# A change to a kernel

A Trainium2 kernel in Tile for eight cores. Each change is traced through the code before it is run; then its result is given, and at the end why.

## The inputs

From the reference program:

~~~python
D_MODEL = 1024
BATCH = 1
SEQ = 256
DEPTH = 2
HEAD_DIM = D_MODEL // 8
DILATED_CONFIGS = ((128, 1), (512, 4), (2048, 16))
N_GROUPS = len(DILATED_CONFIGS)
N_SLOT_HEADS = 4
N_ATTN_HEADS = N_GROUPS * N_SLOT_HEADS
QKV_WIDTH = 3 * N_ATTN_HEADS * HEAD_DIM
ATTN_WIDTH = N_SLOT_HEADS * HEAD_DIM
N_MEM = 256
N_MEM_HEADS = 4
MEM_WIDTH = N_MEM_HEADS * HEAD_DIM
N_FOURIER_GROUPS = 4
FOURIER_GROUP_DIM = HEAD_DIM
FOURIER_WIDTH = N_FOURIER_GROUPS * FOURIER_GROUP_DIM
MIX_WIDTH = ATTN_WIDTH + MEM_WIDTH
D_FF = ((8 * D_MODEL // 3 + 255) // 256) * 256
N_EXPERTS = 8
TOP_K = 2
D_FF_EXPERT = 7 * D_MODEL // 2
ALPHA = (2.0 * DEPTH) ** 0.25
BETA = (8.0 * DEPTH) ** -0.25
LN_EPS = 1e-5
NEG_INF = -1e30
N_EVEN = (DEPTH + 1) // 2
N_ODD = DEPTH // 2
kernel_name = "hybrid_dilated_fourier_memory_moe_encoder"
~~~

The reference program's inputs, by name, type and shape, before any split over the cores:

~~~text
x: bfloat16 [1, 256, 1024]
mem: bfloat16 [1, 256, 1024]
a_w_in: bfloat16 [1, 1024, 5120]
a_w_mem_kv: bfloat16 [1, 1024, 1024]
a_w_out: bfloat16 [1, 1024, 1024]
a_ln1_g: bfloat16 [1, 1024]
a_ln1_b: bfloat16 [1, 1024]
a_ffn_gate: bfloat16 [1, 1024, 2816]
a_ffn_up: bfloat16 [1, 1024, 2816]
a_ffn_down: bfloat16 [1, 2816, 1024]
a_ln2_g: bfloat16 [1, 1024]
a_ln2_b: bfloat16 [1, 1024]
b_w_in: bfloat16 [1, 1024, 1024]
b_fourier_g: bfloat16 [1, 4, 128]
b_w_mem_kv: bfloat16 [1, 1024, 1024]
b_w_out: bfloat16 [1, 1024, 1024]
b_ln1_g: bfloat16 [1, 1024]
b_ln1_b: bfloat16 [1, 1024]
b_router_w: bfloat16 [1, 1024, 8]
b_router_b: bfloat16 [1, 8]
b_moe_gate: bfloat16 [1, 8, 1024, 3584]
b_moe_up: bfloat16 [1, 8, 1024, 3584]
b_moe_down: bfloat16 [1, 8, 3584, 1024]
b_ln2_g: bfloat16 [1, 1024]
b_ln2_b: bfloat16 [1, 1024]
~~~

## The kernel

This version passes the check below. Parts that the changes do not touch are left out, as marked.

~~~python
import numpy as np
import concourse.bass as bass
from concourse import mybir
F32 = mybir.dt.float32
BF = mybir.dt.bfloat16
I32 = mybir.dt.int32
ALU = mybir.AluOpType
AF = mybir.ActivationFunctionType
AX = mybir.AxisListType
GROUPS = [list(range(8))]
ALL = ("core_a", "core_b", "hbm")
ALPHA = float(4.0 ** 0.25)
EPS = 1e-5
BIG = 1e34
def input_shard_spec():
    return {
        "a_ffn_gate": (None, None, ALL),
        "a_ffn_up": (None, None, ALL),
        "a_ffn_down": (None, ALL, None),
        "b_moe_gate": (None, ALL, None, None),
        "b_moe_up": (None, ALL, None, None),
        "b_moe_down": (None, ALL, None, None),
    }
def _bf16(a):
    import ml_dtypes
    return np.ascontiguousarray(a).astype(ml_dtypes.bfloat16)
def _constants():
    p = np.arange(128)
    ident = np.eye(128, dtype=np.float32)
    u = np.zeros((128, 2, 257), np.float32)
    for t in range(2):
        u[:, t, :256] = (t * 128 + p)[:, None] < np.arange(256)[None, :]
        u[:, t, 256] = 1.0
    iota_f = np.broadcast_to(np.arange(256, dtype=np.float32), (128, 256))
    ang = 2 * np.pi * np.outer(p, p) / 128
    cd = np.cos(ang) / np.sqrt(128.0)
    nsd = -np.sin(ang) / np.sqrt(128.0)
    common = np.concatenate([ident, u.reshape(128, 514), iota_f, cd, nsd], axis=1)
    dil = ((64, 1), (64, 4), (64, 16))
    q = np.arange(256)
    core_b = np.zeros((8, 128, 1024), np.float32)
    core_f = np.zeros((8, 128, 152), np.float32)
    slopes = np.exp2(-(np.arange(1, 13, dtype=np.float32) * np.float32(8.0 / 12)))
    for c in range(8):
        if c < 6:
            g, a = c // 2, c % 2
            side, d = dil[g]
            diff = q[None, :] - q[:, None]
            ok = (diff % d == 0) & (np.abs(diff) <= side * d)
            dm = np.where(ok, np.abs(diff), BIG)
            for h in range(2):
                sl = -slopes[g * 4 + 2 * a + h]
                hi = np.float32(_bf16(np.array([sl]))[0])
                core_f[c, :, h] = hi
                core_f[c, :, 20 + h] = sl - hi
            rel = [a, 2 + a, 4 + a]
        else:
            dm = np.zeros((256, 256))
            rel = [c]
        core_b[c, :, 0:512] = dm.reshape(2, 128, 256).transpose(1, 0, 2).reshape(128, 512)
        half = c // 4
        s = np.arange(256)
        sp = half * 128 + p
        ang = 2 * np.pi * np.outer(s, sp) / 256
        cs = np.concatenate([np.cos(ang), np.sin(ang)], axis=1) / 16.0
        core_b[c, :, 512:1024] = cs.reshape(2, 128, 256).transpose(1, 0, 2).reshape(128, 512)
        core_f[c, :, 2:10] = -1e30
        for r in rel:
            core_f[c, :, 2 + r] = 0.0
        core_f[c, 0:8, 10:18] = np.eye(8)
        core_f[c, c, 18] = 1.0
        core_f[c, :, 22] = p
        core_f[c, :, 23] = p + 128
        core_f[c, :, 24:152] = ident * ALPHA
    dist = np.concatenate([_bf16(core_b[:, :, 0:512]), core_f.view(_bf16(ident).dtype)], axis=2)
    return _bf16(common), np.ascontiguousarray(dist), _bf16(core_b[:, :, 512:1024])
def kernel(tc, ins, outs):
    nc = tc.nc
    common_np, dist_np, dft_np = _constants()
    cst_common = nc.inline_tensor(common_np, name="cst_common")
    cst_dist = nc.inline_tensor(dist_np, name="cst_dist")
    cst_dft = nc.inline_tensor(dft_np, name="cst_dft")
    V, A, P, S, G = nc.vector, nc.scalar, nc.tensor, nc.sync, nc.gpsimd
    from contextlib import ExitStack
    with ExitStack() as es:
        ET = mybir.EngineType
        es.enter_context(tc.manual_schedule(engines={ET.SP, ET.Activation, ET.PE, ET.DVE}))
        keep = es.enter_context(tc.sbuf_pool(name="keep", bufs=1))
        psp = es.enter_context(tc.psum_pool(name="psp", bufs=4))
        def pbig(dt=F32):
            return psp.tile([128, 512 if dt == F32 else 1024], dt, tag="big", name="pbig")
        def ph(dt=F32):
            return psp.tile([128, 512 if dt == F32 else 1024], dt, tag="h", name="ph", bufs=3)
        warm_bank = [psp.tile([128, 512], F32, tag="w", name="warm", bufs=1)]
        zb = keep.tile([128, 512], BF, name="zb")
        V.memset(zb[:], 0.0)
        def warm(n):
            for _ in range(n):
                P.matmul(warm_bank[0][:], lhsT=zb[:, 0:128], rhs=zb[:], start=True, stop=True)
        cmn = keep.tile([128, 1154], BF, name="cmn")
        cb = keep.tile([128, 512 + 304], BF, name="cb")
        cft = keep.tile([128, 512], BF, name="cft")
        cf = cb[:, 512:816].bitcast(F32)
        ident = cmn[:, 0:128]
        cd = cmn[:, 898:1026]
        nsd = cmn[:, 1026:1154]
        iota_f = cmn[:, 642:898]
        alphaI = cf[:, 24:152]
        BLK, XO = 24576, 6 * 24576 + 16384
        arena = es.enter_context(tc.sbuf_pool(name="arena", bufs=1))
        cur = {}
        def at(region, shape, dt, name):
            n = int(np.prod(shape[1:])) * (2 if dt == BF else 4)
            o = cur.get(region, region)
            cur[region] = o + (n + 31) // 32 * 32
            return arena.tile(shape, dt, name=name, offset=o)
        wg = [arena.tile([128, 8, 512], BF, name=f"wg{j}", offset=j * BLK) for j in range(4)]
        wu = [arena.tile([128, 8, 512], BF, name=f"wu{j}", offset=j * BLK + 8192) for j in range(4)]
        wd = [arena.tile([128, 4, 1024], BF, name=f"wd{j}", offset=j * BLK + 16384) for j in range(4)]
        R4, R5, R6, RX = 4 * BLK, 5 * BLK, 6 * BLK, XO + 8192
        xr = at(R4, [128, 2, 1024], BF, "xr")
        mr = at(R4, [128, 2, 1024], BF, "mr")
# ... lines 123 to 132 left out
        S.dma_start(out=xr[:, 0, :], in_=xin[:, 0, :])
        S.dma_start(out=cmn[:, 0:128], in_=cst_common[:, 0:128])
        S.dma_start(out=xr[:, 1, :], in_=xin[:, 1, :])
        S.dma_start(out=mr[:], in_=ins["mem"][0].rearrange("(t p) d -> p t d", p=128))
# ... lines 137 to 142 left out
        gb = keep.tile([128, 72], F32, name="gb")
        ones = keep.tile([128, 128], F32, name="ones")
        xres = keep.tile([128, 8, 32], F32, name="xres")
        k2T = keep.tile([128, 256], BF, name="k2T")
        v2 = keep.tile([128, 2, 128], BF, name="v2")
        w2in = at(XO, [128, 8, 256], BF, "w2in")
        w2out = at(XO, [128, 2, 1024], BF, "w2out")
        rw = keep.tile([128, 8, 8], BF, name="rw")
        rwf = keep.tile([128, 8, 8], F32, name="rwf")
        src = keep.tile([128, 8, 8, 32], BF, name="src")
        recv = keep.tile([128, 8, 256], BF, name="recv")
        every = keep.tile([128, 8, 256], BF, name="every")
        lgx = keep.tile([8, 8, 32], F32, name="lgx")
        lgs = keep.tile([8, 32], F32, name="lgs")
        lgc = keep.tile([8, 1], F32, name="lgc")
        pay = keep.tile([128, 256], BF, name="pay")
        zt = keep.tile([128, 8, 32], F32, name="zt")
        sq = keep.tile([128, 8, 32], F32, name="sq")
        st = keep.tile([128, 64], F32, name="st")
        ms = keep.tile([128, 64], F32, name="ms")
        tm = keep.tile([128, 64], F32, name="tm")
        onesb = keep.tile([128, 128], BF, name="onesb")
        epsc = keep.tile([128, 1], F32, name="epsc")
        SYNC = mybir.DependencyInfo(mybir.DependencyClass.Sync, mybir.DependencyReason.DATA)
        queue = []
        def pump(us, after):
            while queue and us > 0.3:
                us -= queue[0][0]
                for d in queue.pop(0)[1]():
                    if after is not None:
                        tc.add_manual_dep(d.ins, after.ins.name, SYNC, reason="pace")
        def rsqrt(o, i):
            A.activation(out=o, in_=i, func=AF.Ln, bias=epsc[:, 0:1], scale=1.0)
            return A.activation(out=o, in_=o, func=AF.Exp, scale=-0.5)
        def table(silu):
            A.preload_act_table_set("silu_and_others" if silu else "natural_log_exp_and_others")
        table(False)
        def copy(eng, o, i):
            return A.activation(out=o, in_=i, func=AF.Copy) if eng is A else V.tensor_copy(o, i)
        def a2a():
            with tc.collective(replica_groups=GROUPS, shared_outs=[recv[:]], sems=1) as cc:
                (sem,) = cc.sems
                inc = cc.remote_dma_broadcast_einops(
                    recv[:], src[:].rearrange("p s b t -> p s (b t)"), remote_sem=sem,
                    rearrange="R p S f -> S p R f")
                cc.wait_inc(sem, inc, acquire=[recv[:]])
        def ag(dst, s, pat="R p f -> S p R f"):
            with tc.collective(replica_groups=GROUPS, shared_outs=[dst], sems=1) as cc:
                (sem,) = cc.sems
                inc = cc.remote_dma_broadcast_einops(dst, s, remote_sem=sem, repeat=pat)
                cc.wait_inc(sem, inc, acquire=[dst])
        def agx(extra=False):
            dst = every[:].rearrange("p b (r t) -> p b r t", r=8)
            with tc.collective(replica_groups=GROUPS, shared_outs=[every[:], lgx[:]] if extra else [every[:]],
                               sems=2 if extra else 1) as cc:
                if extra:
                    inc2 = cc.remote_dma_broadcast_einops(lgx[:], lgs[:], remote_sem=cc.sems[1],
                                                          repeat="R p f -> S p R f")
                inc = cc.remote_dma_broadcast_einops(dst, pay[:].rearrange("p (b t) -> p b t", b=8),
                                                     remote_sem=cc.sems[0], repeat="R p b t -> S p b R t")
                if extra:
                    cc.wait_inc(cc.sems[1], inc2, acquire=[lgx[:]])
                cc.wait_inc(cc.sems[0], inc, acquire=[every[:]])
        xflat = xres[:].rearrange("p b t -> p (b t)")
        def residual():
            ps = pbig()
            P.matmul(ps[:, 0:256], lhsT=alphaI, rhs=xflat, start=True, stop=False, skip_group_check=True)
            return ps
        def layernorm(ps, gi, bi, n=(0, 0, 0), router=False, last=False):
            for r in range(8):
                P.matmul(ps[:, 0:256], lhsT=ident, rhs=recv[:, r, :], start=False, stop=r == 7, skip_group_check=True)
            z = ps[:, 0:256].rearrange("p (b t) -> p b t", b=8)
            bt = lambda ap: ap.rearrange("p b t -> p t b")
            A.activation(out=sq[:].rearrange("p b t -> p (b t)"), in_=ps[:, 0:256], func=AF.Square)
            i = V.tensor_reduce(out=st[:, 0:32], in_=bt(z), axis=AX.X, op=ALU.add)
            pump(n[0], i)
            pm, pe = ph(), ph()
            P.matmul(pm[:, 0:32], lhsT=ones[:], rhs=st[:, 0:32], start=True, stop=True)
            i = V.tensor_reduce(out=st[:, 32:64], in_=bt(sq[:]), axis=AX.X, op=ALU.add)
            pump(n[1], i)
            warm(1)
            P.matmul(pe[:, 0:32], lhsT=ones[:], rhs=st[:, 32:64], start=True, stop=True)
            i = V.tensor_copy(ms[:, 0:32], pm[:, 0:32])
            pump(n[2], i)
            V.tensor_tensor(out=tm[:, 0:32], in0=ms[:, 0:32], in1=ms[:, 0:32], op=ALU.mult)
            V.tensor_tensor(out=tm[:, 32:64], in0=pe[:, 0:32], in1=tm[:, 0:32], op=ALU.subtract)
            rsqrt(tm[:, 0:32], tm[:, 32:64])
            bc = lambda ap: ap.unsqueeze(1).to_broadcast([128, 8, 32])
            bg = lambda ap: ap.unsqueeze(2).to_broadcast([128, 8, 32])
            V.tensor_tensor(out=zt[:], in0=z, in1=bc(ms[:, 0:32]), op=ALU.subtract)
            V.tensor_tensor(out=sq[:], in0=zt[:], in1=bg(gb[:, gi * 8:gi * 8 + 8]), op=ALU.mult)
            if router:
                psm = ph()
                for b in range(8):
                    P.matmul(psm[0:8, 32:64], lhsT=rwf[:, b, :], rhs=sq[:, b, :], start=b == 0, stop=b == 7)
                V.tensor_tensor(out=lgs[:], in0=psm[0:8, 32:64], in1=tm[0:8, 0:32], op=ALU.mult)
                V.tensor_scalar(out=lgs[:], in0=lgs[:], scalar1=lgc[:, 0:1], scalar2=None, op0=ALU.add)
            V.tensor_tensor(out=zt[:], in0=sq[:], in1=bc(tm[:, 0:32]), op=ALU.mult)
            i = V.tensor_tensor(out=pay[:].rearrange("p (b t) -> p b t", b=8), in0=zt[:],
                                in1=bg(gb[:, bi * 8:bi * 8 + 8]), op=ALU.add)
            if not last:
                V.tensor_tensor(out=xres[:], in0=zt[:], in1=bg(gb[:, bi * 8:bi * 8 + 8]), op=ALU.add)
            return i
        def evac_y(j, ps):
            return copy(V if j % 2 == 0 else A, src[:, :, 2 * j:2 * j + 2, :].rearrange("p s b t -> p b s t"),
                        ps[:].rearrange("p (b s t) -> p b s t", b=2, s=8))
        win = ins["a_w_in"][0].rearrange("(c p) f -> p c f", p=128)
        wmk = ins["a_w_mem_kv"][0].rearrange("(c p) f -> p c f", p=128)
        own = lambda t, lo, hi: t[bass.ds(pid, 1), :, lo:hi].rearrange("o p f -> (o p) f")
        def either(t, a, b, between):
            i1 = S.dma_start(out=t, in_=a, cond=pid < 6, bounds_check="skip_entire_dma")
            between()
            i2 = S.dma_start(out=t, in_=b, cond=pid >= 6, bounds_check="skip_entire_dma")
            tc.declare_no_dep(i2.ins, i1.ins, reason="only one of the two runs")
            return i1
        def reads(mm, load):
            tc.add_manual_dep(mm.ins, load.ins.name, SYNC, reason="either load")
        S.dma_start(out=wq[:], in_=win[:, :, bass.ds(pid * 256 + ismem * 3072, 256)])
        wk_a = either(wk[:], win[:, :, bass.ds(pid * 256 + 1536, 256)], wmk[:, :, bass.ds(par * 256, 256)],
                      lambda: S.dma_start(out=cb[:], in_=own(cst_dist, 0, 816)))
        wv_a = either(wv[:], win[:, :, bass.ds(pid * 256 + 3072, 256)], wmk[:, :, bass.ds(par * 256 + 512, 256)],
                      lambda: S.dma_start(out=wo[:], in_=ins["a_w_out"][
                          0, bass.ds(par * 256 + ismem * 512, 256), :].rearrange("(c p) d -> p c d", p=128)))
        V.memset(ones[:], 1.0 / 1024.0)
        V.memset(onesb[:], 1.0)
        V.memset(epsc[:], EPS)
        mg = ins["b_moe_gate"][0, 0].rearrange("(c p) f -> p c f", p=128)
        mu = ins["b_moe_up"][0, 0].rearrange("(c p) f -> p c f", p=128)
        md = ins["b_moe_down"][0, 0].rearrange("(c p) d -> p c d", p=128)
        wkv = ins["b_w_mem_kv"][0].rearrange("(c p) f -> p c f", p=128)
        w2i = ins["b_w_in"][0].rearrange("(c p) f -> p c f", p=128)
        def dma(out, in_, us):
            return us, lambda: [S.dma_start(out=out, in_=in_)]
        def pair(t, w, i):
            return [dma(t[:, c:c + 4, i * 128:(i + 1) * 128], w[:, c:c + 4, bass.ds(grp * 128 + i * 512, 128)], 0.75)
                    for c in (0, 4)]
        def halves(t, w):
            return [dma(t[:, c:c + 4, :], w[:, c:c + 4, :], 1.1) for c in (0, 4)]
        for i, k in enumerate(("a_ln1_g", "a_ln1_b", "a_ln2_g", "a_ln2_b", "b_ln1_g", "b_ln1_b", "b_ln2_g",
                               "b_ln2_b")):
            G.dma_start(out=gr[i * 8:(i + 1) * 8, :], in_=ins[k][0].rearrange("(b p) -> b p", p=128))
        G.dma_start(out=gr[64:65, 0:8], in_=ins["b_router_b"][:, :])
        G.dma_start(out=gr[65:66, :], in_=ins["b_fourier_g"][0, bass.ds(grp, 1), :])
        queue += halves(fg, ins["a_ffn_gate"][0].rearrange("(c p) f -> p c f", p=128))
        queue += halves(fu, ins["a_ffn_up"][0].rearrange("(c p) f -> p c f", p=128))
        queue += [dma(fd[:, i, :], ins["a_ffn_down"][0, i * 128:i * 128 + 128, :], 0.8) for i in range(2)]
        queue += [dma(fd[0:96, 2, :], ins["a_ffn_down"][0, 256:352, :], 0.6)] + pair(w2kv, wkv, 0) + pair(w2kv, wkv, 1)
        queue += [dma(cmn[:, 128:1154], cst_common[:, 128:1154], 0.8), dma(cft[:], own(cst_dft, 0, 512), 0.4)]
        queue += pair(w2in, w2i, 0) + pair(w2in, w2i, 1)
        queue += [dma(w2out[:, i, :], ins["b_w_out"][0, bass.ds(grp * 128 + i * 512, 128), :], 0.8) for i in range(2)]
        queue += [dma(rw[:], ins["b_router_w"][0].rearrange("(c p) e -> p c e", p=128), 0.45)]
        def block(j):
            q = []
            for t, w in ((wg, mg), (wu, mu)):
                for c in range(0, 8, 2):
                    q.append((0.8, lambda t=t, w=w, c=c: dma(t[j][:, c:c + 2, :], w[:, c:c + 2, j * 512:(j + 1) * 512], 0)[1]()))
            if j < 6:
                for i in range(4):
                    q.append((0.8, lambda i=i: dma(wd[j][:, i, :], md[:, j * 4 + i, :], 0)[1]()))
            return q
        for j in range(4):
            queue += block(j)
        pump(4.0, None)
        warm(8)
        xmT = at(R5, [128, 2, 8, 256], BF, "xmT")
        def transposed(i, r):
            for t in range(2):
                for k in range(2):
                    pt = pbig(BF)
                    for c in range(4):
                        P.transpose(pt[:, c * 128:(c + 1) * 128],
                                    r[:, t, (4 * k + c) * 128:(4 * k + c + 1) * 128], ident)
                    copy(A if k else V, xmT[:, i, 4 * k:4 * k + 4, t * 128:(t + 1) * 128],
                         pt[:, 0:512].rearrange("p (c f) -> p c f", c=4))
        transposed(0, xr)
        warm(2)
        transposed(1, mr)
        qT = at(R5, [128, 2, 256], BF, "qT")
        kT = at(R5, [128, 2, 256], BF, "kT")
        vv = at(R5, [128, 2, 256], BF, "vv")
        dg = at(R6, [128, 2, 2, 128], BF, "dg")
        pq = ph()
        for h in range(2):
            for c in range(8):
                P.matmul(pq[:, h * 256:(h + 1) * 256], lhsT=wq[:, c, h * 128:(h + 1) * 128],
                         rhs=xmT[:, 0, c, :], start=c == 0, stop=c == 7)
        A.activation(out=qT[:].rearrange("p h f -> p (h f)"), in_=pq[:], func=AF.Copy, scale=float(128 ** -0.5))
        for h in range(2):
            for i, c in ((0, h), (1, 20 + h)):
                V.tensor_scalar(out=dg[:, h, i, :], in0=ident, scalar1=cf[:, c:c + 1], scalar2=None, op0=ALU.mult)
        xkv = lambda c, lo, n: xmT[:, bass.ds(ismem, 1), c, lo:lo + n].rearrange("p o f -> p (o f)")
        for h in range(2):
            pk = ph()
# ... lines 336 to 348 left out
        for t in range(2):
# ... lines 350 to 356 left out
            for h in range(2):
                k = t * 2 + h
                last = A.activation(out=pr[:, t, h, :], in_=sc[t][:, h * 256:(h + 1) * 256], func=AF.Exp,
                                    bias=nm[:, k:k + 1], scale=1.0, accum_out=ml[:, 4 + k:5 + k])
        V.tensor_copy(xres[:], xmT[:, 0, :, bass.ds(pid * 32, 32)])
        pv = ph()
        for t in range(2):
            for c in range(8):
                reads(P.matmul(pv[:, t * 256:(t + 1) * 256], lhsT=xkv(c, t * 128, 128), rhs=wv[:, c, :],
                               start=c == 0, stop=c == 7), wv_a)
        copy(A, vv[:].rearrange("p t f -> p (t f)"), pv[:])
        mlx = at(R6, [128, 8, 8], F32, "mlx")
        pump(2.5, last)
        ag(mlx[:], ml[:])
        prT = at(R5, [128, 2, 2, 2, 128], BF, "prT")
        for t in range(2):
            pt = ph(BF)
            for h in range(2):
                for kc in range(2):
                    o = (h * 2 + kc) * 128
                    P.transpose(pt[:, o:o + 128], pr[:, t, h, kc * 128:(kc + 1) * 128], ident)
            copy(V, prT[:, t].rearrange("p h k q -> p (h k q)"), pt[:, 0:512])
        po = pbig()
        for t in range(2):
# ... lines 381 to 385 left out
        pt = ph(BF)
# ... lines 387 to 390 left out
        V.tensor_tensor(out=mm[:], in0=mlx[:, :, 0:4], in1=cf[:, 2:10].unsqueeze(2).to_broadcast([128, 8, 4]),
                        op=ALU.add)
        mx = at(R6, [128, 4], F32, "mx")
        V.tensor_reduce(out=mx[:], in_=mm[:].rearrange("p r k -> p k r"), axis=AX.X, op=ALU.max)
        ee = at(R6, [128, 9, 4], F32, "ee")
        V.tensor_tensor(out=ee[:, 0:8, :], in0=mm[:], in1=mx[:].unsqueeze(1).to_broadcast([128, 8, 4]),
                        op=ALU.subtract)
        V.tensor_tensor(out=ee[:, 8, :], in0=ml[:, 0:4], in1=mx[:], op=ALU.subtract)
        A.activation(out=ee[:].rearrange("p r k -> p (r k)"), in_=ee[:].rearrange("p r k -> p (r k)"), func=AF.Exp)
        V.tensor_tensor(out=mm[:], in0=ee[:, 0:8, :], in1=mlx[:, :, 4:8], op=ALU.mult)
        V.tensor_reduce(out=mx[:], in_=mm[:].rearrange("p r k -> p k r"), axis=AX.X, op=ALU.add)
        V.reciprocal(mx[:], mx[:])
        hw = at(R6, [128, 4], F32, "hw")
        last = V.tensor_tensor(out=hw[:], in0=ee[:, 8, :], in1=mx[:], op=ALU.mult)
        pump(2.2, last)
        ob = at(R5, [128, 4, 128], BF, "ob")
        pt = ph(BF)
        for t in range(2):
            V.tensor_tensor(out=ob[:, 2 * t:2 * t + 2, :], in0=po[:, t * 256:(t + 1) * 256].rearrange("p (h d) -> p h d", h=2),
                            in1=hw[:, 2 * t:2 * t + 2].unsqueeze(2).to_broadcast([128, 2, 128]), op=ALU.mult)
            for h in range(2):
                o = h * 256 + t * 128
                P.transpose(pt[:, o:o + 128], ob[:, t * 2 + h, :], ident)
        oT = at(R6, [128, 2, 256], BF, "oT")
        copy(V, oT[:].rearrange("p h q -> p (h q)"), pt[:, 0:512])
        warm(1)
        for j in range(4):
            py = pbig()
            for i in range(2):
                for h in range(2):
                    b = 2 * j + i
                    P.matmul(py[:, i * 256:(i + 1) * 256], lhsT=wo[:, h, b * 128:(b + 1) * 128], rhs=oT[:, h, :],
                             start=h == 0, stop=h == 1)
            last = evac_y(j, py)
        pump(3.2, last)
        a2a()
        ps = residual()
        warm(6)
        last = layernorm(ps, 0, 1, n=(1.6, 0.8, 0.8))
        table(True)
        pump(3.2, last)
        agx()
        warm(12)
        hs = at(RX, [128, 3, 256], F32, "hs")
        ha = at(RX, [128, 3, 256], BF, "ha")
        for f in range(3):
            m = 128 if f < 2 else 96
            pg = ph()
            for w, o in ((fg, 0), (fu, 256)):
                for c in range(8):
                    P.matmul(pg[0:m, o:o + 256], lhsT=w[:, c, f * 128:f * 128 + m],
                             rhs=every[:, c, :], start=c == 0, stop=c == 7)
            last = A.activation(out=hs[0:m, f, :], in_=pg[0:m, 0:256], func=AF.Silu)
            pump((3.2, 2.4, 1.6)[f], last)
            V.tensor_tensor(out=ha[0:m, f, :], in0=hs[0:m, f, :], in1=pg[0:m, 256:512], op=ALU.mult)
        pys = [pbig() for _ in range(4)]
        for part in ((0, 1), (2,)):
            for j in range(4):
                for i in range(2):
                    for f in part:
                        m = 128 if f < 2 else 96
                        b = 2 * j + i
                        P.matmul(pys[j][:, i * 256:(i + 1) * 256], lhsT=fd[0:m, f, b * 128:(b + 1) * 128],
                                 rhs=ha[0:m, f, :], start=f == 0 and i == 0, stop=f == 2, skip_group_check=True)
                if part == (2,):
                    last = evac_y(j, pys[j])
        table(False)
        pump(3.2, last)
        a2a()
        pk = ph()
        for c in range(8):
            P.matmul(pk[:, 0:256], lhsT=w2kv[:, c, 0:128], rhs=xmT[:, 1, c, :], start=c == 0, stop=c == 7)
        copy(A, k2T[:], pk[:, 0:256])
        pv = ph()
        for t in range(2):
            for c in range(8):
                P.matmul(pv[:, t * 128:(t + 1) * 128], lhsT=xmT[:, 1, c, t * 128:(t + 1) * 128],
                         rhs=w2kv[:, c, 128:256], start=c == 0, stop=c == 7)
        copy(A, v2[:].rearrange("p t f -> p (t f)"), pv[:, 0:256])
        V.tensor_copy(rwf[:], rw[:])
        ps = residual()
        pc = ph()
        for b in range(8):
            P.matmul(pc[0:8, 0:1], lhsT=rwf[:, b, :], rhs=gb[:, 40 + b:41 + b], start=b == 0, stop=b == 7)
        V.tensor_tensor(out=lgc[:], in0=pc[0:8, 0:1], in1=gb[0:8, 64:65], op=ALU.add)
        last = layernorm(ps, 2, 3, n=(1.6, 0.8, 0.8))
        pump(3.2, last)
        agx()
        V.memset(src[:], 0.0)
        ps = residual()
        warm(10)
        cur[RX] = RX
        cur.pop(XO)
        for j in (4, 5, 6):
            wg.append(arena.tile([128, 8, 512], BF, name=f"wg{j}", offset=j * BLK))
            wu.append(arena.tile([128, 8, 512], BF, name=f"wu{j}", offset=j * BLK + 8192))
            if j < 6:
                wd.append(arena.tile([128, 4, 1024], BF, name=f"wd{j}", offset=j * BLK + 16384))
            queue += block(j)
        pq, pu0, ps2, pu1 = ph(), ph(), ph(), pbig()
        pu = (pu0, pu1)
        def proj_u(t):
            for c in range(8):
                P.matmul(pu[t][:, 0:128], lhsT=every[:, c, t * 128:(t + 1) * 128], rhs=w2in[:, c, 0:128],
                         start=c == 0, stop=c == 7)
# ... lines 496 to 499 left out
        last = A.activation(out=q2T[:], in_=pq[:, 0:128], func=AF.Copy, scale=float(128 ** -0.5))
# ... lines 501 to 507 left out
        V.bn_stats(out=bs[:, 0, :], in_=pu0[:, 0:128])
        m2 = at(RX, [128, 1], F32, "m2")
        V.tensor_reduce(out=m2[:], in_=ps2[:, 0:256], axis=AX.X, op=ALU.max)
        V.bn_aggr(out=mv[:, 0, :], in_=bs[:, 0, :])
        last = V.tensor_scalar(out=m2[:], in0=m2[:], scalar1=-1.0, scalar2=None, op0=ALU.mult)
        pump(1.6, last)
        V.bn_stats(out=bs[:, 1, :], in_=pu1[:, 0:128])
        p2e = at(RX, [128, 256], BF, "p2e")
        l2 = at(RX, [128, 1], F32, "l2")
        A.activation(out=p2e[:], in_=ps2[:, 0:256], func=AF.Exp, bias=m2[:, 0:1], scale=1.0, accum_out=l2[:, 0:1])
        V.bn_aggr(out=mv[:, 1, :], in_=bs[:, 1, :])
# ... lines 519 to 521 left out
        last = V.tensor_scalar(out=p2n[:], in0=p2e[:], scalar1=l2[:, 0:1], scalar2=None, op0=ALU.mult)
# ... lines 523 to 527 left out
        pt = ph(BF)
# ... lines 529 to 537 left out
        last = A.activation(out=tt[:], in_=p1[:, 0:256], func=AF.Copy, scale=gb[:, 65:66])
# ... lines 539 to 549 left out
        for k in (1, 0):
            for j in range(2):
                for i in range(4):
                    b = 4 * j + i
                    P.matmul(pys[j][:, i * 128:(i + 1) * 128], lhsT=w2out[:, k, b * 128:(b + 1) * 128],
                             rhs=mixT[:, k, :], start=k == 1 and i == 0, stop=k == 0, skip_group_check=True)
        for j in range(2):
            last = copy(A if j else V, src[:, bass.ds(half * 4, 4), 4 * j:4 * j + 4, :].rearrange("p s b t -> p b s t"),
                        pys[j][:].rearrange("p (b s t) -> p b s t", b=4, s=4))
        pump(3.2, last)
        a2a()
        warm(7)
        last = layernorm(ps, 4, 5, n=(1.6, 0.8, 0.8), router=True)
        pump(999, last)
        agx(True)
        warm(6)
        psm = ph()
        for t in range(2):
            P.matmul(psm[:, t * 9:(t + 1) * 9], lhsT=lgx[:, t * 4:(t + 1) * 4, :].rearrange("p r t -> p (r t)"),
                     rhs=cf[0:8, 10:19], start=True, stop=True)
        lg = at(RX, [128, 2, 9], F32, "lg")
        V.tensor_copy(lg[:].rearrange("p t e -> p (t e)"), psm[:, 0:18])
        mx8 = at(RX, [128, 2, 8], F32, "mx8")
        for t in range(2):
            V.max(out=mx8[:, t, :], in_=lg[:, t, 0:8])
        mk = at(RX, [128, 2], F32, "mk")
        V.tensor_tensor(out=mk[:], in0=lg[:, :, 8], in1=mx8[:, :, 1], op=ALU.is_ge)
        mkb = at(RX, [128, 2], BF, "mkb")
        V.tensor_copy(mkb[:], mk[:])
        mb = at(RX, [128, 2, 128], BF, "mb")
        V.tensor_copy(mb[:], mk[:].unsqueeze(2).to_broadcast([128, 2, 128]))
        for t in range(2):
            for t2 in range(2):
                P.matmul(psm[:, 64 + t:65 + t], lhsT=cmn[:, 128 + t2 * 257 + t * 128:128 + t2 * 257 + (t + 1) * 128],
                         rhs=mkb[:, t2:t2 + 1], start=t2 == 0, stop=t2 == 1)
        for t2 in range(2):
            P.matmul(psm[:, 66:67], lhsT=onesb[:], rhs=mkb[:, t2:t2 + 1], start=t2 == 0, stop=t2 == 1)
        x3 = src[:].rearrange("p s b t -> p (s b t)").rearrange("p (t f) -> p t f", t=2)
        pts = []
        for t in range(2):
            for k in range(2):
                pt = pbig(BF)
                for b in range(4):
                    P.transpose(pt[:, b * 128:(b + 1) * 128], every[:, 4 * k + b, t * 128:(t + 1) * 128], ident)
                pts.append(pt)
        ni = at(RX, [128, 1], I32, "ni")
        V.tensor_scalar(out=ni[:], in0=psm[:, 66:67], scalar1=1.0, scalar2=None, op0=ALU.max)
        pos = at(RX, [128, 2], F32, "pos")
        V.tensor_copy(pos[:], psm[:, 64:66])
        sel = at(RX, [128, 2, 256], BF, "sel")
        for t in range(2):
            V.tensor_scalar(out=sel[:, t, :], in0=iota_f, scalar1=pos[:, t:t + 1], scalar2=mk[:, t:t + 1],
                            op0=ALU.is_equal, op1=ALU.mult)
        for q, eng in ((0, A), (1, V), (2, A), (3, A)):
            copy(eng, x3[:, q // 2, (q % 2) * 512:(q % 2 + 1) * 512], pts[q][:, 0:512])
        SHP = {}
        for eng in (P, A, V):
            nreg = eng.value_load(ni[0:1, 0:1], min_val=1, max_val=256)
            shp = eng.shape_register(0)
            eng.move_shape([shp], [[(1, nreg)]])
            SHP[eng] = shp
        on = lambda eng, ap: ap.shape_from_register(SHP[eng])
        xe = at(XO, [128, 8, 256], BF, "xe")
        for j in range(4):
            px = pbig()
            for i in range(2):
                b = 2 * j + i
                for t in range(2):
                    P.matmul(on(P, px[:, i * 256:(i + 1) * 256]), lhsT=x3[:, t, b * 128:(b + 1) * 128],
                             rhs=on(P, sel[:, t, :]), start=t == 0, stop=t == 1, skip_group_check=True)
            for i in range(2):
                b = 2 * j + i
                eng = A if j % 2 else V
                copy(eng, on(eng, xe[:, b, :]), on(eng, px[:, i * 256:(i + 1) * 256]))
        dd = at(RX, [128, 2, 2], F32, "dd")
        V.tensor_tensor(out=dd[:, :, 0], in0=mx8[:, :, 1], in1=mx8[:, :, 0], op=ALU.subtract)
        V.tensor_tensor(out=dd[:, :, 1], in0=lg[:, :, 8], in1=mx8[:, :, 0], op=ALU.subtract)
        A.activation(out=dd[:].rearrange("p t e -> p (t e)"), in_=dd[:].rearrange("p t e -> p (t e)"), func=AF.Exp)
        table(True)
        we = at(RX, [128, 2], F32, "we")
        V.tensor_scalar(out=we[:], in0=dd[:, :, 0], scalar1=1.0, scalar2=None, op0=ALU.add)
        V.reciprocal(we[:], we[:])
        V.tensor_tensor(out=we[:], in0=we[:], in1=dd[:, :, 1], op=ALU.mult)
        V.tensor_tensor(out=we[:], in0=we[:], in1=mk[:], op=ALU.mult)
        wb = at(RX, [128, 2, 128], BF, "wb")
        V.tensor_copy(wb[:], we[:].unsqueeze(2).to_broadcast([128, 2, 128]))
        swT = at(RX, [128, 2, 256], BF, "swT")
        wbs = at(RX, [128, 256], F32, "wbs")
        def scatter_weights():
            pp, pw = ph(), ph()
            for t in range(2):
                P.matmul(pp[:, 0:256], lhsT=mb[:, t, :], rhs=cmn[:, 128 + t * 257:128 + t * 257 + 256],
                         start=t == 0, stop=t == 1)
            for t in range(2):
                P.matmul(pw[:, t * 128:(t + 1) * 128], lhsT=wb[:, t, :], rhs=ident, start=True, stop=True)
            V.tensor_copy(wbs[:], pw[:, 0:256])
            for s in range(2):
                V.scalar_tensor_tensor(out=swT[:, s, :], in0=pp[:, 0:256], scalar=cf[:, 22 + s:23 + s], in1=wbs[:],
                                       op0=ALU.is_equal, op1=ALU.mult)
        gp = [psp.tile([128, 512], F32, tag="w", name="gp0", bufs=1)]
        up = [ph()]
        yp = [pbig() for _ in range(4)]
        act = [at(XO, [128, 2, 256], BF, f"act{i}") for i in range(3)]
        sg = [at(RX, [128, 2, 256], F32, f"sg{i}") for i in range(2)]
        def down(fs, j):
            for f in fs:
                w = wd[f // 4][:, f % 4, :]
                for b in (2 * j, 2 * j + 1):
                    P.matmul(on(P, yp[j][:, (b % 2) * 256:(b % 2) * 256 + 256]),
                             lhsT=w[:, b * 128:(b + 1) * 128], rhs=on(P, act[(f // 2) % 3][:, f % 2, :]),
                             start=f == 0 and b % 2 == 0, stop=f == 27, skip_group_check=True)
        for t_ in sg:
            G.memset(t_[:], 0.0)
        for it in range(14):
# ... lines 664 to 679 left out
            if it == 2:
                wd.append(arena.tile([128, 4, 1024], BF, name="wd6", offset=0))
                S.dma_start(out=wd[6][:], in_=md[:, 24:28, :])
            if it > 0:
                for f in (2 * it - 2, 2 * it - 1):
                    for j in range(4):
                        down((f,), j)
        yT = every
        for j in range(4):
            down((26, 27), j)
            eng = A if j % 2 else V
            for b in (2 * j, 2 * j + 1):
                copy(eng, on(eng, yT[:, b, :]), on(eng, yp[j][:, (b % 2) * 256:(b % 2) * 256 + 256]))
        yy = xe[:].rearrange("p b f -> p (b f)").rearrange("p (t f) -> p t f", t=2)
        for s in range(2):
            for k in range(2):
                pt = ph(BF)
                for b in range(4):
                    P.transpose(pt[:, b * 128:(b + 1) * 128], yT[:, 4 * k + b, s * 128:(s + 1) * 128], ident)
                copy(A if k else V, yy[:, s, k * 512:(k + 1) * 512], pt[:, 0:512])
        for j in range(4):
            py = pbig()
            for i in range(2):
                b = 2 * j + i
                for s in range(2):
                    P.matmul(py[:, i * 256:(i + 1) * 256], lhsT=yy[:, s, b * 128:(b + 1) * 128], rhs=swT[:, s, :],
                             start=s == 0, stop=s == 1)
            last = evac_y(j, py)
        table(False)
        a2a()
        ps = residual()
        warm_bank[0] = psp.tile([128, 512], F32, tag="w", name="warm2", bufs=1)
        warm(6)
        layernorm(ps, 6, 7, last=True)
        fin = arena.tile([32, 1024], BF, name="fin", offset=2 * BLK)
        for k in range(2):
            pt = ph(BF)
            for b in range(4):
                P.transpose(pt[0:32, b * 128:(b + 1) * 128], pay[:, (4 * k + b) * 32:(4 * k + b + 1) * 32], ident)
            copy(A if k else V, fin[:, k * 512:(k + 1) * 512], pt[0:32, 0:512])
        allf = arena.tile([32, 8, 1024], BF, name="allf", offset=BLK)
        ag(allf[:], fin[:])
        S.dma_start(out=outs[0][0].rearrange("(r p) d -> p r d", p=32), in_=allf[:])
~~~

## The check

Each version is built for the chip and then run in the instruction-level simulator with its race detector on. The run must end, and the outputs must be finite and agree with the reference within bounds. A version can fail by a data race, a semaphore race, a deadlock, NaN or inf, wrong values, a read of memory that it has not written, or a refusal by the build. The simulator fills memory that was never written with NaN and refuses most reads of bytes that still belong to an earlier tile. Tile gives a tile its slot at its first write; tiles of one tag take their slots in the order in which the code first writes them, while other ready work may be reordered; a deadlock over slots is found when the kernel is built. The race detector takes semaphore waits and drains, with what follows from them, as order. Queue order serves between TensorE's matmuls and transposes, except in the row-tile case below; on another engine it does not order a compute instruction's write after an earlier compute instruction's read, whatever the distance. It also counts as data races, when nothing orders them, two engines on one PSUM bank and 32-partition quadrant, reads included; two matmuls from different row tiles of one tiling mode into one bank and quadrant; and two Pool instructions in which different Q7 cores both read or both write the same 16 partitions, the cores being counted from each operand's start partition. A wait on an engine's compute instruction covers its earlier compute instructions. Most reads of SBUF or PSUM bytes last written under another tensor's name are refused, padding included.

## Change 1, to the kernel above

~~~diff
--- before.py
+++ after.py
@@ -27,19 +27,16 @@
 def _constants():
     p = np.arange(128)
     ident = np.eye(128, dtype=np.float32)
-    u = np.zeros((128, 2, 257), np.float32)
-    for t in range(2):
-        u[:, t, :256] = (t * 128 + p)[:, None] < np.arange(256)[None, :]
-        u[:, t, 256] = 1.0
+    tri = (p[:, None] < p[None, :]).astype(np.float32)
     iota_f = np.broadcast_to(np.arange(256, dtype=np.float32), (128, 256))
     ang = 2 * np.pi * np.outer(p, p) / 128
     cd = np.cos(ang) / np.sqrt(128.0)
     nsd = -np.sin(ang) / np.sqrt(128.0)
-    common = np.concatenate([ident, u.reshape(128, 514), iota_f, cd, nsd], axis=1)
+    common = np.concatenate([ident, tri, iota_f, cd, nsd], axis=1)
     dil = ((64, 1), (64, 4), (64, 16))
     q = np.arange(256)
     core_b = np.zeros((8, 128, 1024), np.float32)
-    core_f = np.zeros((8, 128, 152), np.float32)
+    core_f = np.zeros((8, 128, 24), np.float32)
     slopes = np.exp2(-(np.arange(1, 13, dtype=np.float32) * np.float32(8.0 / 12)))
     for c in range(8):
         if c < 6:
@@ -71,7 +68,6 @@
         core_f[c, c, 18] = 1.0
         core_f[c, :, 22] = p
         core_f[c, :, 23] = p + 128
-        core_f[c, :, 24:152] = ident * ALPHA
     dist = np.concatenate([_bf16(core_b[:, :, 0:512]), core_f.view(_bf16(ident).dtype)], axis=2)
     return _bf16(common), np.ascontiguousarray(dist), _bf16(core_b[:, :, 512:1024])
 def kernel(tc, ins, outs):
@@ -97,15 +93,16 @@
         def warm(n):
             for _ in range(n):
                 P.matmul(warm_bank[0][:], lhsT=zb[:, 0:128], rhs=zb[:], start=True, stop=True)
-        cmn = keep.tile([128, 1154], BF, name="cmn")
-        cb = keep.tile([128, 512 + 304], BF, name="cb")
+        cmn = keep.tile([128, 768], BF, name="cmn")
+        cb = keep.tile([128, 560], BF, name="cb")
         cft = keep.tile([128, 512], BF, name="cft")
-        cf = cb[:, 512:816].bitcast(F32)
+        cf = cb[:, 512:560].bitcast(F32)
         ident = cmn[:, 0:128]
-        cd = cmn[:, 898:1026]
-        nsd = cmn[:, 1026:1154]
-        iota_f = cmn[:, 642:898]
-        alphaI = cf[:, 24:152]
+        tri = cmn[:, 128:256]
+        iota_f = cmn[:, 256:512]
+        cd = cmn[:, 512:640]
+        nsd = cmn[:, 640:768]
+        alphaI = keep.tile([128, 128], F32, name="alphaI")[:]
         BLK, XO = 24576, 6 * 24576 + 16384
         arena = es.enter_context(tc.sbuf_pool(name="arena", bufs=1))
         cur = {}
@@ -147,7 +144,7 @@
         v2 = keep.tile([128, 2, 128], BF, name="v2")
         w2in = at(XO, [128, 8, 256], BF, "w2in")
         w2out = at(XO, [128, 2, 1024], BF, "w2out")
-        rw = keep.tile([128, 8, 8], BF, name="rw")
+        rw = keep.tile([8, 1024], BF, name="rw")
         rwf = keep.tile([128, 8, 8], F32, name="rwf")
         src = keep.tile([128, 8, 8, 32], BF, name="src")
         recv = keep.tile([128, 8, 256], BF, name="recv")
@@ -259,7 +256,7 @@
             tc.add_manual_dep(mm.ins, load.ins.name, SYNC, reason="either load")
         S.dma_start(out=wq[:], in_=win[:, :, bass.ds(pid * 256 + ismem * 3072, 256)])
         wk_a = either(wk[:], win[:, :, bass.ds(pid * 256 + 1536, 256)], wmk[:, :, bass.ds(par * 256, 256)],
-                      lambda: S.dma_start(out=cb[:], in_=own(cst_dist, 0, 816)))
+                      lambda: S.dma_start(out=cb[:], in_=own(cst_dist, 0, 560)))
         wv_a = either(wv[:], win[:, :, bass.ds(pid * 256 + 3072, 256)], wmk[:, :, bass.ds(par * 256 + 512, 256)],
                       lambda: S.dma_start(out=wo[:], in_=ins["a_w_out"][
                           0, bass.ds(par * 256 + ismem * 512, 256), :].rearrange("(c p) d -> p c d", p=128)))
@@ -287,10 +284,10 @@
         queue += halves(fu, ins["a_ffn_up"][0].rearrange("(c p) f -> p c f", p=128))
         queue += [dma(fd[:, i, :], ins["a_ffn_down"][0, i * 128:i * 128 + 128, :], 0.8) for i in range(2)]
         queue += [dma(fd[0:96, 2, :], ins["a_ffn_down"][0, 256:352, :], 0.6)] + pair(w2kv, wkv, 0) + pair(w2kv, wkv, 1)
-        queue += [dma(cmn[:, 128:1154], cst_common[:, 128:1154], 0.8), dma(cft[:], own(cst_dft, 0, 512), 0.4)]
+        queue += [dma(cmn[:, 128:768], cst_common[:, 128:768], 0.5), dma(cft[:], own(cst_dft, 0, 512), 0.4)]
         queue += pair(w2in, w2i, 0) + pair(w2in, w2i, 1)
         queue += [dma(w2out[:, i, :], ins["b_w_out"][0, bass.ds(grp * 128 + i * 512, 128), :], 0.8) for i in range(2)]
-        queue += [dma(rw[:], ins["b_router_w"][0].rearrange("(c p) e -> p c e", p=128), 0.45)]
+        queue += [dma(rw[:], ins["b_router_w"][0].rearrange("(c p) e -> c (p e)", p=128), 0.1)]
         def block(j):
             q = []
             for t, w in ((wg, mg), (wu, mu)):
@@ -302,7 +299,7 @@
             return q
         for j in range(4):
             queue += block(j)
-        pump(4.0, None)
+        pump(4.6, None)
         warm(8)
         xmT = at(R5, [128, 2, 8, 256], BF, "xmT")
         def transposed(i, r):
@@ -317,6 +314,7 @@
         transposed(0, xr)
         warm(2)
         transposed(1, mr)
+        V.tensor_scalar(out=alphaI, in0=ident, scalar1=ALPHA, scalar2=None, op0=ALU.mult)
         qT = at(R5, [128, 2, 256], BF, "qT")
         kT = at(R5, [128, 2, 256], BF, "kT")
         vv = at(R5, [128, 2, 256], BF, "vv")
@@ -366,7 +364,7 @@
                                start=c == 0, stop=c == 7), wv_a)
         copy(A, vv[:].rearrange("p t f -> p (t f)"), pv[:])
         mlx = at(R6, [128, 8, 8], F32, "mlx")
-        pump(2.5, last)
+        pump(3.1, last)
         ag(mlx[:], ml[:])
         prT = at(R5, [128, 2, 2, 2, 128], BF, "prT")
         for t in range(2):
@@ -402,7 +400,7 @@
         V.reciprocal(mx[:], mx[:])
         hw = at(R6, [128, 4], F32, "hw")
         last = V.tensor_tensor(out=hw[:], in0=ee[:, 8, :], in1=mx[:], op=ALU.mult)
-        pump(2.2, last)
+        pump(3.3, last)
         ob = at(R5, [128, 4, 128], BF, "ob")
         pt = ph(BF)
         for t in range(2):
@@ -428,7 +426,7 @@
         warm(6)
         last = layernorm(ps, 0, 1, n=(1.6, 0.8, 0.8))
         table(True)
-        pump(3.2, last)
+        pump(3.8, last)
         agx()
         warm(12)
         hs = at(RX, [128, 3, 256], F32, "hs")
@@ -455,7 +453,7 @@
                 if part == (2,):
                     last = evac_y(j, pys[j])
         table(False)
-        pump(3.2, last)
+        pump(3.7, last)
         a2a()
         pk = ph()
         for c in range(8):
@@ -467,14 +465,17 @@
                 P.matmul(pv[:, t * 128:(t + 1) * 128], lhsT=xmT[:, 1, c, t * 128:(t + 1) * 128],
                          rhs=w2kv[:, c, 128:256], start=c == 0, stop=c == 7)
         copy(A, v2[:].rearrange("p t f -> p (t f)"), pv[:, 0:256])
-        V.tensor_copy(rwf[:], rw[:])
+        pt = ph(BF)
+        for e in range(8):
+            P.transpose(pt[:, e * 8:(e + 1) * 8], rw[:].rearrange("c (p e) -> c e p", e=8)[:, e, :], ident[0:8, 0:8])
+        V.tensor_copy(rwf[:], pt[:, 0:64].rearrange("p (e c) -> p c e", e=8))
         ps = residual()
         pc = ph()
         for b in range(8):
             P.matmul(pc[0:8, 0:1], lhsT=rwf[:, b, :], rhs=gb[:, 40 + b:41 + b], start=b == 0, stop=b == 7)
         V.tensor_tensor(out=lgc[:], in0=pc[0:8, 0:1], in1=gb[0:8, 64:65], op=ALU.add)
         last = layernorm(ps, 2, 3, n=(1.6, 0.8, 0.8))
-        pump(3.2, last)
+        pump(4.8, last)
         agx()
         V.memset(src[:], 0.0)
         ps = residual()
@@ -559,6 +560,8 @@
         pump(3.2, last)
         a2a()
         warm(7)
+        xe = at(XO, [128, 8, 256], BF, "xe")
+        G.memset(xe[:], 0.0)
         last = layernorm(ps, 4, 5, n=(1.6, 0.8, 0.8), router=True)
         pump(999, last)
         agx(True)
@@ -578,10 +581,9 @@
         V.tensor_copy(mkb[:], mk[:])
         mb = at(RX, [128, 2, 128], BF, "mb")
         V.tensor_copy(mb[:], mk[:].unsqueeze(2).to_broadcast([128, 2, 128]))
-        for t in range(2):
-            for t2 in range(2):
-                P.matmul(psm[:, 64 + t:65 + t], lhsT=cmn[:, 128 + t2 * 257 + t * 128:128 + t2 * 257 + (t + 1) * 128],
-                         rhs=mkb[:, t2:t2 + 1], start=t2 == 0, stop=t2 == 1)
+        P.matmul(psm[:, 64:65], lhsT=tri, rhs=mkb[:, 0:1], start=True, stop=True)
+        P.matmul(psm[:, 65:66], lhsT=onesb[:], rhs=mkb[:, 0:1], start=True, stop=False)
+        P.matmul(psm[:, 65:66], lhsT=tri, rhs=mkb[:, 1:2], start=False, stop=True)
         for t2 in range(2):
             P.matmul(psm[:, 66:67], lhsT=onesb[:], rhs=mkb[:, t2:t2 + 1], start=t2 == 0, stop=t2 == 1)
         x3 = src[:].rearrange("p s b t -> p (s b t)").rearrange("p (t f) -> p t f", t=2)
@@ -607,9 +609,13 @@
             nreg = eng.value_load(ni[0:1, 0:1], min_val=1, max_val=256)
             shp = eng.shape_register(0)
             eng.move_shape([shp], [[(1, nreg)]])
-            SHP[eng] = shp
-        on = lambda eng, ap: ap.shape_from_register(SHP[eng])
-        xe = at(XO, [128, 8, 256], BF, "xe")
+            more = (nreg - 1) // 128
+            SHP[eng, 0] = shp
+            for k, w in ((1, 128), (2, 256), (3, 512)):
+                if (eng is P) != (k == 3):
+                    SHP[eng, k] = eng.shape_register(k)
+                    eng.move_shape([SHP[eng, k]], [[(1, more * (w - 1) + 1)]])
+        on = lambda eng, ap, k=0: ap.shape_from_register(SHP[eng, k])
         for j in range(4):
             px = pbig()
             for i in range(2):
@@ -637,9 +643,9 @@
         wbs = at(RX, [128, 256], F32, "wbs")
         def scatter_weights():
             pp, pw = ph(), ph()
-            for t in range(2):
-                P.matmul(pp[:, 0:256], lhsT=mb[:, t, :], rhs=cmn[:, 128 + t * 257:128 + t * 257 + 256],
-                         start=t == 0, stop=t == 1)
+            P.matmul(pp[:, 0:128], lhsT=mb[:, 0, :], rhs=tri, start=True, stop=True)
+            P.matmul(pp[:, 128:256], lhsT=mb[:, 0, :], rhs=onesb[:], start=True, stop=False)
+            P.matmul(pp[:, 128:256], lhsT=mb[:, 1, :], rhs=tri, start=False, stop=True)
             for t in range(2):
                 P.matmul(pw[:, t * 128:(t + 1) * 128], lhsT=wb[:, t, :], rhs=ident, start=True, stop=True)
             V.tensor_copy(wbs[:], pw[:, 0:256])
@@ -691,32 +697,44 @@
             for b in (2 * j, 2 * j + 1):
                 copy(eng, on(eng, yT[:, b, :]), on(eng, yp[j][:, (b % 2) * 256:(b % 2) * 256 + 256]))
         yy = xe[:].rearrange("p b f -> p (b f)").rearrange("p (t f) -> p t f", t=2)
-        for s in range(2):
-            for k in range(2):
-                pt = ph(BF)
-                for b in range(4):
-                    P.transpose(pt[:, b * 128:(b + 1) * 128], yT[:, 4 * k + b, s * 128:(s + 1) * 128], ident)
-                copy(A if k else V, yy[:, s, k * 512:(k + 1) * 512], pt[:, 0:512])
+        for k in range(2):
+            pt = ph(BF)
+            for b in range(4):
+                P.transpose(pt[:, b * 128:(b + 1) * 128], yT[:, 4 * k + b, 0:128], ident)
+            copy(A if k else V, yy[:, 0, k * 512:(k + 1) * 512], pt[:, 0:512])
+        for k in range(2):
+            pt = ph(BF)
+            for b in range(4):
+                P.matmul(on(P, pt[:, b * 128:(b + 1) * 128], 1), lhsT=yT[:, 4 * k + b, 128:256], rhs=on(P, ident, 1),
+                         start=True, stop=True, is_transpose=True)
+            eng = A if k else V
+            copy(eng, on(eng, yy[:, 1, k * 512:(k + 1) * 512], 3), on(eng, pt[:, 0:512], 3))
         for j in range(4):
             py = pbig()
             for i in range(2):
                 b = 2 * j + i
-                for s in range(2):
-                    P.matmul(py[:, i * 256:(i + 1) * 256], lhsT=yy[:, s, b * 128:(b + 1) * 128], rhs=swT[:, s, :],
-                             start=s == 0, stop=s == 1)
+                P.matmul(py[:, i * 256:(i + 1) * 256], lhsT=yy[:, 0, b * 128:(b + 1) * 128], rhs=swT[:, 0, :],
+                         start=True, stop=False, skip_group_check=True)
+                P.matmul(on(P, py[:, i * 256:(i + 1) * 256], 2), lhsT=yy[:, 1, b * 128:(b + 1) * 128],
+                         rhs=on(P, swT[:, 1, :], 2), start=False, stop=True, skip_group_check=True)
             last = evac_y(j, py)
         table(False)
         a2a()
         ps = residual()
         warm_bank[0] = psp.tile([128, 512], F32, tag="w", name="warm2", bufs=1)
-        warm(6)
+        warm(8)
         layernorm(ps, 6, 7, last=True)
-        fin = arena.tile([32, 1024], BF, name="fin", offset=2 * BLK)
+        fin = [arena.tile([32, 512], BF, name=f"fin{k}", offset=2 * BLK + k * 1024) for k in range(2)]
+        allf = [arena.tile([32, 8, 512], BF, name=f"allf{k}", offset=BLK + k * 8192) for k in range(2)]
         for k in range(2):
             pt = ph(BF)
             for b in range(4):
                 P.transpose(pt[0:32, b * 128:(b + 1) * 128], pay[:, (4 * k + b) * 32:(4 * k + b + 1) * 32], ident)
-            copy(A if k else V, fin[:, k * 512:(k + 1) * 512], pt[0:32, 0:512])
-        allf = arena.tile([32, 8, 1024], BF, name="allf", offset=BLK)
-        ag(allf[:], fin[:])
-        S.dma_start(out=outs[0][0].rearrange("(r p) d -> p r d", p=32), in_=allf[:])
+            copy(V if k else A, fin[k][:], pt[0:32, 0:512])
+        with tc.collective(replica_groups=GROUPS, shared_outs=[allf[0][:], allf[1][:]], sems=2) as cc:
+            incs = [cc.remote_dma_broadcast_einops(allf[k][:], fin[k][:], remote_sem=cc.sems[k],
+                                                   repeat="R p f -> S p R f") for k in range(2)]
+            for k in range(2):
+                cc.wait_inc(cc.sems[k], incs[k], acquire=[allf[k][:]])
+        for k in range(2):
+            S.dma_start(out=outs[0][0].rearrange("(r p) d -> p r d", p=32)[:, :, k * 512:(k + 1) * 512], in_=allf[k][:])
~~~

### Trace

1. Hunks in order.
- `_constants`: `u` (514 columns) becomes `tri` (128); `core_f` shrinks from 152 to 24 columns.
- `cmn` [128,768], `cb` [128,560], slices renumbered; `alphaI` is its own F32 keep tile.
- `rw` becomes [8,1024], loaded contiguously; eight PE transposes into a new `ph(BF)` build `rwf`.
- Pump budgets change.
- `xe` is allocated earlier, with a Pool memset.
- Position matmuls use `tri`/`onesb`, in `psm` and `pp`.
- Shape registers 1, 2 (PE) and 3 (ACT, DVE) are added.
- `yy[:, 1]`, its transposes and its product run under those registers.
- `warm(8)`; `fin`/`allf` are halved, under one collective with two semaphores and two output DMAs.

2. Constant widths. `common` is 128+128+256+128+128 = 768. The slices 128:256, 256:512, 512:640 and 640:768 match that order. `dist` is 512 + 24·2 = 560, and `cf` has 24 F32 columns; the highest printed index is `22 + s` = 23. The bitcast starts at byte 1024, so it is 4-byte aligned. Whether an omitted line indexes old `cmn` columns is not visible; the named views moved consistently.

3. Is `alphaI` written before it is read? `V.tensor_scalar(out=alphaI, in0=ident, scalar1=ALPHA...)` stands after `transposed(1, mr)`; the first `residual()` comes after the first `a2a()`. It is a bf16 0/1 input times an fp32 immediate into F32 SBUF, the same value as the removed constant.

4. Do the pumps issue every load before its reader in code? The loop runs while `us > 0.3`.
- 4.6: fg×2, fu×2 leave 0.2.
- 3.1: fd 0.8, 0.8, 0.6, one w2kv 0.75 leave 0.15.
- 3.3: three w2kv leave 1.05, `cmn` 0.5, `cft` 0.4 leave 0.15.
- 3.2: four w2in leave 0.2.
- First layernorm: 1.6 takes both w2out; 0.8 takes `rw` (0.1) and one block item; 0.8 takes one more.

So `rw` is issued in the first layernorm, two collectives before the router transposes. `cmn[:, 128:768]` goes out long before `tri`, `iota_f` or `cd` are needed. Hidden pumps could only issue loads sooner.

5. Do the larger budgets push blocks 4 to 6 out too soon? Block items issued: 2 by the first layernorm, 5 at 3.8, then 4+3+2 in the FFN, 5 at 3.7, 4 in the second layernorm, 6 at 4.8: 31 of the 48 in blocks 0 to 3. Those write below `R4`, where no printed `at` call places anything. Blocks 4 to 6 join the queue only after the second `agx()`, by which time `xmT` has had its last printed reads.

6. Router weights. Row c of `rw` holds w[c·128+p, e] at p·8+e. The view `"c (p e) -> c e p"` at e is [8,128] with step 8; with `ident[0:8, 0:8]` it gives [128,8] at `pt[:, e*8:(e+1)*8]`. Unit step, even count and 16-byte starts satisfy the word-pair rule that the Trainium skill's PSUM page gives for 2-byte transposes. `"p (e c) -> p c e"` is a DVE read of bf16 PSUM, legal at any element-aligned address, into F32 SBUF. The result is w[c·128+p, e], as before. Every transpose has K=8 from partition 0, so one row tile.

7. Does the extra `ph` tile block the three slots? The order is pk, pv, pt, pc. `pk` and `pv` end with ACT copies and `pt` with the `rwf` copy; `pc` takes pk's slot, whose copy waits on nothing later. Then pm and pe follow. No cycle forms.

8. SBUF: `alphaI` +512, `rw` +1920, `cmn` −772, `cb` −512: about +1.1 KiB per partition. Omitted allocations prevent forming a total; this stays a small residual risk.

9. Early `xe`. No `at(XO...)` call lies between the new and old positions, so `xe` and `act` keep their addresses. At XO, `xe` may cover `w2in` bytes; all `w2in` and `w2out` matmuls are written earlier, so the memset depends on readers that need nothing from Pool's later work. The memset fills SBUF, which Pool may write, and the collectives behind it on Pool merely start later. Later register-shaped copies to `xe` are ordered after it as overlapping writes to one tile.

10. Positions. `tri[p', p]` is p' < p. Column 64 is tri with mask 0; column 65 is ones with mask 0 plus tri with mask 1. Each `start=True` clears bits of the bank, but earlier groups there are closed, so nothing accumulates afterwards onto cleared columns. `pp[:, 0:128]` and `pp[:, 128:256]` follow the same order and reproduce the old 257-wide product.

11. Registers. `(eng is P) != (k == 3)` gives PE 1 and 2, ACT and DVE 3. Uses: `on(P, ..., 1)`, `on(P, ..., 2)`, `on(eng, ..., 3)` with eng ACT or DVE; all defined. `more` for n = 1, 128, 129, 256 is 0, 0, 1, 1; widths are 1, 1, w, w. Whether four register indices and an expression count are accepted the Trainium skill does not say; `pid * 256 + ismem * 3072` shows expressions in use elsewhere.

12. n ≤ 128. Each transpose writes one column at `b*128`; an odd count zeroes the neighbouring half-word, inside `pt`. The copy, width 1, reads only column 0, which b=0 wrote. `yy[:, 1]` otherwise keeps bytes of `xe[:, 4:8]`: gathered values or memset zeros, all under the name `xe`, all finite. Does this poison `py`? The second product touches one column, with `swT[:, 1, 0]`; a row there needs position p+128 with nonzero weight, and fewer than 129 tokens are selected, while an unselected token's `we` was multiplied by `mk`. The contribution is 0 times finite.

13. n ≥ 129. Width 128 transposes fill 512 columns before the 512-wide copy. `yT` columns beyond n hold the old `every` payload, finite, and meet zero weights. For `py`, the first matmul writes all 256 columns with `start=True`, and the second adds to bits just set. For i=1 the start clears the i=0 bits only after that half is complete.

14. Output tail. `fin` halves are 1024 bytes at 2·BLK; `allf` halves are 8192 bytes at BLK and BLK+8192, ending at BLK+16384 below `fin`. Each `fin` has one writer with its own PSUM tile. The collective lists both destinations in `shared_outs`, each broadcast has its own semaphore, and `wait_inc` acquires that half before its DMA: the same structure as `agx(True)`. The two DMAs write disjoint column halves of the output.

15. Weighing: no fault was found in the printed lines. The riskiest new access is PE reading unwritten parts of `yy[:, 1]`, closed by `G.memset(xe[:], 0.0)` under the same tile. Remaining doubt lies with space, the builder's acceptance of the register-shaped `is_transpose` matmul, and the omitted lines. The forecast is a pass.

Verdict before the run: it passes the check (chance of passing: 81 in 100).

### Result

The version passed the check.

## Why change 1 passed

A near version read memory that it had not written, or went out of bounds:

~~~text
concourse.bass_interp.WorkerFailure: Worker process crashed during simulation: 1 (exit code 1), 2 (exit code 1), 3 (exit code 1), 4 (exit code 1), 5 (exit code 1), 6 (exit code 1), 7 (exit code 1), 8 (exit code 1)
Worker 1 raised RuntimeError: Attempt to read data for sbuf tensor xe_1133 (id: 103) accessed memory that's potentially conflicting with
- w2in_226 (line 113, id: 39)
(The other workers' errors are in this exception's `raised`, and on stderr.)
~~~

From that version to this one:

~~~diff
--- before.py
+++ after.py
@@ -561,4 +561,6 @@
         a2a()
         warm(7)
+        xe = at(XO, [128, 8, 256], BF, "xe")
+        G.memset(xe[:], 0.0)
         last = layernorm(ps, 4, 5, n=(1.6, 0.8, 0.8), router=True)
         pump(999, last)
@@ -615,5 +617,4 @@
                     eng.move_shape([SHP[eng, k]], [[(1, more * (w - 1) + 1)]])
         on = lambda eng, ap, k=0: ap.shape_from_register(SHP[eng, k])
-        xe = at(XO, [128, 8, 256], BF, "xe")
         for j in range(4):
             px = pbig()
~~~

The risky place is `yy[:, 1]`, a view of `xe`. The copies into `xe` are shaped by register 0, and `copy(eng, on(eng, yy[:, 1, k * 512:(k + 1) * 512], 3), ...)` writes one column when `more` is 0. Yet `lhsT=yy[:, 1, b * 128:(b + 1) * 128]` always reads full 128-column blocks. `xe` lies at `XO`, where `w2in` was loaded earlier, so whatever no copy covers would still be `w2in` bytes.

`G.memset(xe[:], 0.0)` closes this: it writes every byte under the name `xe`, before the register-shaped copies. It also keeps the columns that no copy covers finite, so a zero in `swT[:, 1, 0]` gives zero.

The near version differs only in that the memset is absent and the `at(XO, ...)` call stands later. Its message, a read of `xe_1133` conflicting with `w2in_226`, is that read; the reading matmul is not named, but likely is the product with `yy[:, 1]`. The deciding rule, that most reads of bytes last written under another tensor's name are refused, comes from the check and the message. In the kernel before the change, full 512-wide copies filled both halves of `yy` before the product.

On a chip. No chip run of this version is shown, and a pass in the simulator leaves that open.

The trace in hindsight. The forecast was right. Steps 9 and 12 decided it: the memset under the name `xe`, and finite leftovers meeting zero weights. Step 15 names the right access and line.

Step 10 is false in one number: it calls the old product 257 wide, but `rhs=cmn[:, 128 + t * 257:128 + t * 257 + 256]` is 256 columns wide; 257 was the width of each half of `u`, whose last column that product left out. The rest of step 10 stands. The count in step 5 stands too: 2+5+9+5+4+6 is 31, and four blocks of 8 gate/up loads and 4 down loads give 48.

Step 8 left the space total unformed, and step 11 left the register indices and expression counts to the builder; the pass settles both, and the register-shaped transpose, for build and simulator only. Steps 2 and 5 rest partly on left-out lines.

To carry over. When a copy into a reused arena tile is narrowed by a shape register while a later matmul still reads the full width, check that some full-width write under that tile's own name comes first and leaves finite values.
